# A change to a kernel

A Trainium2 kernel in raw Bass. Each change is traced through the code before it is run; then its result is given, and at the end why.

## The inputs

From the reference program:

~~~python
D_MODEL = 2048
BATCH = 1
SEQ = 256
DEPTH = 1
DEC_BATCH = 8
DEC_SEQ = 4
PAST_LEN = 256
PAGE_SIZE = 128
GDN_HEADS = 8
GDN_DK = 128
GDN_DV = 128
GDN_CONV = 4
GDN_CHUNK = 64
GDN_QK_W = GDN_HEADS * GDN_DK
GDN_V_W = GDN_HEADS * GDN_DV
DSA_HEADS = 8
DSA_KV_HEADS = 2
DSA_HEAD_DIM = 128
IDX_HEADS = 8
IDX_DIM = 64
IDX_SCALE = IDX_HEADS ** -0.5 * IDX_DIM ** -0.5
DSA_TOPK = 256
Q_BLOCK = 128
ROPE_THETA = 500000.0
ROPE_FRACTION = 4
D_FF = 5632
FFN_CONV = 3
NORM_EPS = 1e-6
kernel_name = "hybrid_gdn_dsa_convffn_decode_step"
~~~

The reference program's inputs, by name, type and shape:

~~~text
x_prompt: float32 [1, 256, 2048]
x_sample: float32 [8, 4, 2048]
c_prompt: float32 [1, 2048]
c_sample: float32 [8, 2048]
cache_k: float32 [1, 20, 128, 2, 128]
cache_v: float32 [1, 20, 128, 2, 128]
cache_idx_k: float32 [1, 20, 128, 64]
page_table: int32 [8, 2]
state_gdn: float32 [1, 8, 8, 128, 128]
state_gdn_conv: float32 [1, 8, 3, 3072]
state_ffn_conv: float32 [1, 8, 2, 11264]
w_ada: float32 [1, 2048, 12288]
b_ada: float32 [1, 12288]
g_norm1: float32 [1, 2048]
w_in: float32 [1, 2048, 10328]
w_gdn_conv: float32 [1, 4, 3072]
a_log: float32 [1, 8]
dt_bias: float32 [1, 8]
g_gdn_norm: float32 [1, 128]
w_gdn_out: float32 [1, 1024, 2048]
w_dsa_out: float32 [1, 1024, 2048]
w_o: float32 [1, 2048, 2048]
g_norm2: float32 [1, 2048]
w_up: float32 [1, 2048, 11264]
w_ffn_conv: float32 [1, 3, 11264]
b_ffn_conv: float32 [1, 11264]
w_down: float32 [1, 5632, 2048]
g_final: float32 [2048]
~~~

## The kernel

This version passes the check below. Parts that the changes do not touch are left out, as marked.

~~~python
from contextlib import ExitStack
import numpy as np
import concourse.bass as bass
from concourse import mybir
P = 128
D_MODEL, SEQ, DB, TS = 2048, 256, 8, 4
PAGE, PAST, NPOOL = 128, 256, 20
H, DK, CONV = 8, 128, 4
QH, KV, HD = 8, 2, 128
IH, ID = 8, 64
D_FF, FCONV = 5632, 3
ROPE_THETA, EPS = 500000.0, 1e-6
NS = DB * TS
N = SEQ + NS
NC = 1 + DB
NCP = NC + NC % 2
KT = D_MODEL // P
KS, CT = 4, 2
SLOT = KS * CT * P
RAW, RAW_A = 8, 4
RING, RING_A = 4, 2
QKV_T, Z_T, DSA_T = 3 * H, H, 16
FT = D_FF // P
FC = 4
NCH = FT // FC
HB = 4
LV = 7
L_S = PAST + TS
TOPK_P, TOPK_S = min(256, SEQ // 4), min(256, L_S // 4)
IDX_SCALE = IH ** -0.5 * ID ** -0.5
NEG_MASK, NEG_TAKEN, BIG = -2.0e38, -3.0e38, 1.0e30
HI_S = (CONV - 1) * DB
HI_F = (FCONV - 1) * DB
V_BADA = 0
V_G1 = V_BADA + 6 * KT
V_G2 = V_G1 + KT
V_GF = V_G2 + KT
V_WC = V_GF + KT
V_WF = V_WC + CONV * QKV_T
V_BF = V_WF + FCONV * 2 * FT
V_GN = V_BF + 2 * FT
V_ALL = V_GN + 1
PHASES = [("ada1", 2 * KT // CT * (KT // KS)), ("small", KT // KS), ("qkv", QKV_T // CT * (KT // KS)), ("z", Z_T // CT * (KT // KS)),
# ... lines 44 to 46 left out
BASE = {}
_b = 0
for _n, _c in PHASES:
    BASE[_n] = _b
    _b += _c
NSLOTS = _b
SUPERS = ((0, 4), (4, 4), (8, 3))
# ... lines 54 to 60 left out
def ffn_slots():
    per, up_of = 4 * (KT // KS) + KT // CT, (0, KT // KS, 2 * (KT // KS) + KT // CT, 3 * (KT // KS) + KT // CT)
    out = []
    for first, count in SUPERS:
        for c in range(first, first + count):
            for q in range(4):
                at = BASE["ffn"] + (q * (KT // KS) if c == 0 else per * c - KT // CT + up_of[q])
                out += [at + k for k in range(KT // KS)]
        for m in range(KT // CT):
            for c in range(first, first + count):
                out.append(BASE["last"] + m if c == NCH - 1 else BASE["ffn"] + per * c + 3 * KT // CT + m)
    return out
# ... lines 73 to 125 left out
CONST_SIZE = {"ident": P, "ones": P, "incl": P, "lev": LV * P, "smask": 4 * NS, "maskb": DB * NS,
              "bcol": DB, "rope": 4 * N, "rotm": 2 * P, "causal": 2 * SEQ, "causal_s": L_S,
              "sel": H, "fold": NCP, "eps": 1, "one": 1}
def decoder_step(nc, A, O):
    f32, f32r, i32 = mybir.dt.float32, mybir.dt.float32r, mybir.dt.int32
    ALU, ACT, AX = mybir.AluOpType, mybir.ActivationFunctionType, mybir.AxisListType
    ds = bass.ds
    ctx = ExitStack()
    with ctx:
        base0 = ((nc.sbuf_base + 31) // 32) * 32
        class Place:
            def __init__(self, at):
                self.at = at
            def take(self, name, shape, dt=f32):
                size = 4 * int(np.prod(shape[1:]))
                t = nc.alloc_sbuf_tensor_at(name, shape, dt, offset=self.at)
                self.at += (size + 31) // 32 * 32
                return t
# ... lines 144 to 158 left out
        ada = fixed.take("ada", [P, 6 * KT, NC])
        cact = fixed.take("cact", [P, KT, 2, NCP], f32r)
        ptab = fixed.take("ptab", [1, DB * (PAST // PAGE)], i32)
        heads_v = fixed.take("heads_v", [H, 2])
        cond_t = Place(fixed.at).take("cond_t", [2 * NCP, CT * P])
        rsb = fixed.take("rsb", [P, N])
        h_hi = fixed.take("h_hi", [P, KT, N], f32r)
        h_lo = fixed.take("h_lo", [P, KT, N], f32r)
        rest_a = Place(fixed.at).take("rest_a", [P, RAW_A, KS, CT * P], f32r)
        raw_a = fixed.take("raw_a", [P, RAW_A, KS, CT * P])
        hi_a = fixed.take("hi_a", [P, RING_A, KS, CT * P], f32r)
        ring_at = fixed.at
        hi_b = fixed.take("hi_b", [P, RING - RING_A, KS, CT * P], f32r)
        rest_b = Place(fixed.at).take("rest_b", [P, RAW - RAW_A, KS, CT * P], f32r)
        raw_b = fixed.take("raw_b", [P, RAW - RAW_A, KS, CT * P])
        raw = [raw_a[:, r, :, :] for r in range(RAW_A)] + [raw_b[:, r, :, :] for r in range(RAW - RAW_A)]
        rest = [rest_a[:, r, :, :] for r in range(RAW_A)] + [rest_b[:, r, :, :] for r in range(RAW - RAW_A)]
        w_hi = [hi_a[:, q, :, :] for q in range(RING_A)] + [hi_b[:, q, :, :] for q in range(RING - RING_A)]
        rest_at = fixed.at
        pl = Place(rest_at)
# ... lines 179 to 199 left out
        sm_t = ip.take("sm_t", [H, 2, N])
        assert ip.at <= qkv_at
        np_ = Place(qkv_at)
        sq = np_.take("sq", [P, 2, N])
        ht = np_.take("ht", [P, HB, N])
        hf = np_.take("hf", [P, HB, N])
        amul = np_.take("amul", [P, KT, NC])
        c_f = np_.take("c_f", [P, KT, NCP])
        gp = Place(ring_at)
        gc_t = gp.take("gc_t", [P, 3, H])
# ... lines 210 to 242 left out
        o_b = gq.take("o_b", [P, N])
        assert gp.at <= rest_at
        dp = Place(ring_at)
        v_c = dp.take("v_c", [P, DB, PAST // PAGE, KV * HD])
# ... lines 247 to 249 left out
        kt_c = dq_.take("kt_c", [P, DB, KV, L_S])
        assert dq_.at <= dsa_at
        dr = Place(dp.at)
        sc_p = dr.take("sc_p", [P, 2, SEQ])
# ... lines 254 to 259 left out
        vtok_s = dr.take("vtok_s", [P, KV * HD])
        assert dr.at <= rest_at, (dr.at, rest_at)
        dt_ = Place(tail_at)
        iqm = dt_.take("iqm", [P, IH, DB // 2, NS])
# ... lines 264 to 269 left out
        bias_p = dw.take("bias_p", [P, P + SEQ])
        assert dw.at <= tail_at
        du = Place(dsa_at + 12 * N * 4)
        dt2 = Place(tail_at)
        rtmp = dt2.take("rtmp", [P, N])
        q_m = dt2.take("q_m", [P, DB, NS])
        p_tm = dt2.take("p_tm", [P, 2, DB, NS])
        assert dt2.at <= tail_at + 4 * 4 * DB * NS + 4 * 2 * L_S
        q_r = du.take("q_r", [P, N])
        s_p = du.take("s_p", [P, P + SEQ])
        s_s = du.take("s_s", [NS, L_S])
        stat = du.take("stat", [P, 4, 3])
        assert du.at <= dsa_at + DSA_T * N * 4
        p_t = dt_.take("p_t", [P, 3, P])
        pn = dt_.take("pn", [NS, NS])
# ... lines 285 to 303 left out
        for q_ in (pl, gq, dt_, mp, fp, fh):
            assert q_.at <= nc.sbuf_usable_end, (q_.at, nc.sbuf_usable_end)
        bank = [ctx.enter_context(nc.psum_tensor(f"bank{i}", [P, 512], f32)) for i in range(8)]
        def sem(name):
            return ctx.enter_context(nc.semaphore(name))
        raw_in = [sem(f"raw_in{i}") for i in range(RAW)]
        raw_free = [sem(f"raw_free{i}") for i in range(RAW)]
        hi_ready = sem("hi_ready")
        lo_ready, lo_dve = sem("lo_ready"), sem("lo_dve")
        ring_free = sem("ring_free")
        cond_cp = sem("cond_cp")
        cond_done = sem("cond_done")
# ... lines 316 to 324 left out
        G = {n: sem("gdn_" + n) for n in (
            "sq ssq rowm bc nrm br qk gram kt e d t1 t1t x xs dt t kss ra rt rs u us kend qkd sa S1 ks ssm rb sb o "
            "sin spout ssout dve").split()}
        X = {n: sem("dsa_" + n) for n in (
# ... lines 329 to 336 left out
        gbase = {}
        for name, groups, sets in (("ada1", 2 * KT // CT, 2), ("small", 1, 1), ("qkv", QKV_T // CT, 2), ("z", Z_T // CT, 2),
                                   ("dsa", DSA_T // CT, 2), ("ada2", 4 * KT // CT, 1),
                                   ("out", 4 * (KT // CT), 4), ("wo", KT // CT, 3),
                                   ("up0", 16, 2), ("dn0", 8, 2), ("up1", 16, 2), ("dn1", 8, 2), ("up2", 12, 2), ("dn2", 8, 2)):
            gbase[name] = list(used)
            for s_ in range(sets):
                used[s_] += (groups - s_ + sets - 1) // sets
        def grp(name, sets, g, i=0, per=0):
            return g % sets, gbase[name][g % sets] + g // sets + i * (per // sets)
        stretches, uses = [], [0] * RAW
        for first, end, size in ((0, BASE["ada2"], RAW), (BASE["ada2"], BASE["out"], RAW_A), (BASE["out"], NSLOTS, RAW)):
            stretches.append((first, end, size, list(uses)))
            for s_ in range(end - first):
                uses[s_ % size] += 1
        def raw_at(name, j, i=0, per=0):
            s_ = BASE[name] + j
            first, _, size, before = next(t for t in stretches if t[0] <= s_ < t[1])
            return (s_ - first) % size, before[(s_ - first) % size] + (s_ - first) // size + i * (per // size)
        def wait_group(eng, name, g, i=0, per=0):
            if name == "out":
                j, per_j = 12 * (g // 4) + (3, 7, 9, 11)[g % 4], 3 * per
            elif name[:2] == "dn":
                k = SUPERS[int(name[2])][1]
                j, per_j = k * g + k - 1, k * per
            else:
                j, per_j = 4 * g + 3, 4 * per
            r, use = raw_at(name, j, i, per_j)
            eng.wait_ge(raw_free[r], use + 2)
        GA, XA = 3, 1
        assert (GA * H + XA * QH) * CT == 4 * KT
        def split_at(name, j, i=0, per=0):
            s_ = BASE[name] + j
            return s_ % (RING_A if BASE["ada2"] <= s_ < BASE["out"] else RING), s_ + i * per
        LO_DVE = BASE["small"] // 2
        block = ctx.enter_context(nc.Block())
        @block.sync
        def _(sp):
            def load(r, use, slot):
                sp.wait_ge(raw_free[r], use + 1)
                sp.dma_start(raw[r].rearrange("p k c -> p (k c)"),
                             A["stream"][ds(slot, 1), :, :].rearrange("s p n -> (s p) n")).then_inc(raw_in[r], 16)
            def load_one(r, use, at):
                sp.wait_ge(raw_free[r], use + 1)
                sp.dma_start(raw[r].rearrange("p k c -> p (k c)"), A["stream"][at, :, :]).then_inc(raw_in[r], 16)
            for n, (first, end, size, before) in enumerate(stretches):
                peel = 0
                if n == 2:
                    for r in range(size):
                        if r == RAW_A:
                            sp.wait_ge(X["end"], QH)
                        load(r, before[r], first + r)
                    peel = 1
                    end = BASE["ffn"]
                loops = (end - first) // size
                with sp.Fori(peel, loops) as i:
                    for r in range(size):
                        load(r, i + before[r], i * size + (first + r))
                for r in range(end - first - loops * size):
                    load(r, before[r] + loops, first + loops * size + r)
            for j, at in enumerate(ffn_slots()):
                r, use = raw_at("ffn", j)
                load_one(r, use, at)
            for part in range(4):
                k0, k1 = part * KT // 4, (part + 1) * KT // 4
                sp.wait_ge(y_ready, k1 // 2)
                sp.dma_start(O["y"][:, k0 * N:k1 * N], x[:, k0:k1, :].rearrange("p k n -> p (k n)")).then_inc(out_done, 16)
            sp.wait_ge(out_done, 16 * (7 + 4))
            sp.wait_ge(G["spout"], 16 * (H + 1))
            sp.wait_ge(G["ssout"], 16 * (H + 1))
        @block.gpsimd
        def _(pool):
            for r in range(RAW):
                pool.sem_inc(raw_free[r], 1)
            pool.sem_inc(ring_free, RING)
            pool.sem_inc(sq_used, 2)
            pool.sem_inc(h_lo_ready, HB)
            def lo(name, j, i=0, per=0):
                r, _ = raw_at(name, j, i, per)
                q, cnt = split_at(name, j, i, per)
                pool.wait_ge(hi_ready, cnt + 1)
                nc.gpsimd.tensor_tensor(rest[r], raw[r], w_hi[q].bitcast(f32), ALU.subtract).then_inc(lo_ready, 1)
            def h_rest(base):
                with pool.Fori(0, KT // HB) as i:
                    for s_ in range(HB):
                        pool.wait_ge(h_hi_ready, i * HB + base + s_ + 1)
                        k = i * HB + s_
                        nc.gpsimd.tensor_tensor(h_lo[:, ds(k, 1), :].rearrange("p k n -> p (k n)"), hf[:, s_, :],
                                                h_hi[:, ds(k, 1), :].rearrange("p k n -> p (k n)").bitcast(f32),
                                                ALU.subtract).then_inc(h_lo_ready, 1)
            def run(name, first, count, per):
                with pool.Fori(0, count // per) as i:
                    for j in range(per):
                        lo(name, first + j, i, per)
            pool.wait_ge(c_ready, 1)
            nc.gpsimd.tensor_tensor(cact[:, :, 1, :], c_f[:, :, :], cact[:, :, 0, :].bitcast(f32), ALU.subtract).then_inc(c_ready, 1)
            with pool.Fori(0, LO_DVE // 4) as i:
                for j in range(0, 8, 2):
                    lo("ada1", j, i, 8)
            for j in range(RING):
                lo("small", j)
            h_rest(0)
            run("qkv", 0, BASE["ada2"] - BASE["qkv"], 8)
            run("ada2", 0, BASE["out"] - BASE["ada2"], 8)
            run("out", 0, BASE["ffn"] - BASE["out"], 8)
            for j in range(RING):
                lo("ffn", j)
            h_rest(KT)
            for j in range(RING, 8):
                lo("ffn", j)
            run("ffn", 8, NSLOTS - BASE["ffn"] - 8, 8)
        @block.scalar
        def _(act):
            A_ = nc.scalar.activation
            act.sem_inc(conv_used, 2)
            for g_ in range(4):
                act.sem_inc(grp_free[g_], 1)
            act.dma_start(c_f[:, :, :].rearrange("p k n -> p (k n)"), A["c"]).then_inc(c_in, 16)
            act.dma_start(consts[:, :], A["consts"]).then_inc(const_in, 16)
            act.dma_start(vec[:, :], A["vec"]).then_inc(const_in, 16)
            act.dma_start(heads_v[:, :], A["heads_v"]).then_inc(const_in, 16)
            act.dma_start(x[:, :, :].rearrange("p k n -> p (k n)"), A["x"]).then_inc(x_in, 16)
            act.dma_start(ptab[:, :], A["ptab"]).then_inc(X["load"], 16)
            def hi(name, j, i=0, per=0):
                r, use = raw_at(name, j, i, per)
                q, cnt = split_at(name, j, i, per)
                act.wait_ge(raw_in[r], use * 16 + 16)
                act.wait_ge(ring_free, cnt + 1 + (RING - RING_A if name == "ada2" else 0))
                A_(w_hi[q], raw[r], ACT.Copy).then_inc(hi_ready, 1)
            act.wait_ge(c_in, 16)
            A_(c_f[:, :, :], c_f[:, :, :], ACT.Silu)
            act.drain()
            A_(cact[:, :, 0, :], c_f[:, :, :], ACT.Copy).then_inc(c_ready, 1)
            def squares_of(n, i, s_, tile_done=None, before=0):
                if tile_done is not None:
                    act.wait_ge(tile_done, i * 2 + (before + s_ + 1))
                act.wait_ge(sq_used, i * 2 + n * KT + s_ + 1)
                A_(sq[:, s_, :], x[:, ds(i * 2 + s_, 1), :].rearrange("p k n -> p (k n)"),
                   ACT.Square).then_inc(sq_ready, 1)
            def rms(n):
                act.wait_ge(ssq_ready, n + 1)
                if n == 0:
                    act.wait_ge(cond_done, KT)
                A_(rsb[:, :], bank[7][:, 0:N], ACT.Ln, bias=eps_c, scale=1.0 / D_MODEL)
                act.drain()
                A_(rsb[:, :], rsb[:, :], ACT.Exp, scale=-0.5).then_inc(rs_ready, 1)
            def h_round(base):
                with act.Fori(0, KT // HB) as i:
                    for s_ in range(HB):
                        act.wait_ge(h_t, i * HB + base + s_ + 1)
                        A_(h_hi[:, ds(i * HB + s_, 1), :].rearrange("p k n -> p (k n)"), hf[:, s_, :],
                           ACT.Copy).then_inc(h_hi_ready, 1)
            with act.Fori(0, KT // 2) as i:
                for s_ in range(2):
                    for j in range(4):
                        hi("ada1", 4 * s_ + j, i, 8)
                    act.wait_ge(x_in, 16)
                    squares_of(0, i, s_)
            act.wait_ge(const_in, 48)
            rms(0)
            for j in range(KT // KS):
                hi("small", j)
            h_round(0)
            act.wait_ge(h_t, KT)
            act.dma_start(cst[:, :, 0:HI_S], A["gdn_hist"].rearrange("p (t n) -> p t n", t=QKV_T)).then_inc(const_in, 16)
            LA = 4
            def silu_tiles(g, i=0, per=0):
                for c in range(CT):
                    n = g * CT + c
                    t = i * (per * CT) + n
                    act.wait_ge(conv_y, t + 1)
                    A_(qkv[:, ds(t, 1), :].rearrange("p k n -> p (k n)"), cy[:, c, :],
                       ACT.Silu).then_inc(conv_used, 1)
            for j in range(LA):
                hi("qkv", j)
            with act.Fori(0, 5) as i:
                for j in range(4):
                    hi("qkv", LA + j, i, 8)
                silu_tiles(0, i, 2)
                for j in range(4):
                    hi("qkv", LA + 4 + j, i, 8)
                silu_tiles(1, i, 2)
            for j in range(4):
                hi("qkv", 40 + LA + j)
            silu_tiles(10)
# ... lines 522 to 534 left out
            def z_tiles(g, i=0, per=0):
                bs, _ = grp("z", 2, g)
                wait_group(act, "z", g, i, per)
                for c in range(CT):
                    t = i * (per * CT) + g * CT + c
                    A_(z[:, ds(t, 1), :].rearrange("p k n -> p (k n)"), bank[2 * bs + c][:, 0:N], ACT.Silu)
                act.drain()
                act.sem_inc(grp_free[bs], 1)
# ... lines 543 to 557 left out
            def g_load(h):
                act.dma_start(st_in[:, :, :].rearrange("p b n -> p (b n)"),
                              A["state"][ds(h, 1), :, :].rearrange("h p n -> (h p) n")).then_inc(G["sin"], 16)
# ... lines 561 to 563 left out
            def squares(hr):
                A_(sqb[:, 0, :], qkv[:, ds(hr, 1), :].rearrange("p k n -> p (k n)"), ACT.Square)
                A_(sqb[:, 1, :], qkv[:, ds(hr + H, 1), :].rearrange("p k n -> p (k n)"), ACT.Square).then_inc(G["sq"], 1)
            def norms(n, m):
                act.wait_ge(G["ssq"], n)
                A_(nrm[:, 0, :], bank[2][:, 0:N], ACT.Ln, bias=eps_c)
                A_(nrm[:, 1, :], bank[3][:, 0:N], ACT.Ln, bias=eps_c)
                if m == 3:
                    A_(nrm[:, 2, :], bank[7][:, 0:N], ACT.Ln, bias=eps_c, scale=1.0 / DK)
                act.drain()
                A_(nrm[:, 0:m, :], nrm[:, 0:m, :], ACT.Exp, scale=-0.5).then_inc(G["nrm"], 1)
                act.wait_ge(G["bc"], n)
                for c in range(3):
                    last = A_(br[:, c, :], bank[4 + c][:, 0:N], ACT.Copy)
                last.then_inc(G["br"], 1)
            squares(0)
            norms(1, 2)
# ... lines 581 to 618 left out
            def gather(b, g):
                pid = act.value_load(ptab[0:1, 2 * b + g:2 * b + g + 1], min_val=0, max_val=NPOOL - 1)
                u = ID * (b % 2)
                act.dma_start(ik_c[u:u + ID, b // 2, PAGE * g:PAGE * (g + 1)],
                              A["cik"][ds(pid, 1), :, :].rearrange("s p n -> (s p) n")).then_inc(X["load"], 16)
                act.dma_start(kt_c[:, b, :, PAGE * g:PAGE * (g + 1)],
                              A["ck"][ds(pid, 1), :, :].rearrange("s p (k n) -> (s p) k n", k=KV)).then_inc(X["load"], 16)
                act.dma_start(v_c[:, b, g, :],
                              A["cv"][ds(pid, 1), :, :].rearrange("s p n -> (s p) n")).then_inc(X["load"], 16)
# ... lines 628 to 639 left out
            for n in range(3 * IH):
# ... lines 641 to 643 left out
                if n < 2 * IH:
                    A_(rel[:, n % 2, 0:SEQ], bank[2 + n % 2][:, 0:SEQ], ACT.Relu).then_inc(X["rel"], 1)
                    gather(n // 2, n % 2)
                else:
                    A_(rel[0:NS, n % 2, :], bank[2 + n % 2][0:NS, 0:L_S], ACT.Relu).then_inc(X["rel"], 1)
            act.wait_ge(X["load"], 16 * (1 + 3 * DB * (PAST // PAGE)))
            sc_ = HD ** -0.5
            def sparse_head(h, last):
                j0 = 4 * GA * H
                hi("ada2", j0 + 1, h, 4 * XA)
# ... lines 654 to 661 left out
                hi("ada2", j0 + 3, h, 4 * XA)
                if not last:
                    hi("ada2", j0 + 4, h, 4 * XA)
            with act.Fori(0, QH - 1) as h:
                sparse_head(h, False)
            sparse_head(QH - 1, True)
            def gate_tiles(which, i, g0):
                bs, _ = grp("out", 4, 4 * g0 + which)
                wait_group(act, "out", 4 * g0 + which, i, 8)
                act.wait_ge(mix_done, i * 2 + g0 + 1)
                for c in range(CT):
                    last = A_(sg[:, which, c, :], bank[2 * bs + c][:, 0:N], ACT.Sigmoid)
                last.then_inc(g_sig, 1)
                act.wait_ge(g_sig, (i * 2 + g0) * 2 + which + 1)
                act.sem_inc(grp_free[bs], 1)
# ... lines 677 to 680 left out
            def out_body(i, hold=0):
                for g0 in range(2):
                    for j in range(4):
                        hi("out", LA + 12 * g0 + j, i, 24)
                    gate_tiles(0, i, g0)
                    for j in range(4, 8):
                        hi("out", LA + 12 * g0 + j, i, 24)
                    gate_tiles(1, i, g0)
                    for j in range(8, 12):
                        hi("out", LA + 12 * g0 + j, i, 24)
# ... lines 691 to 697 left out
            for j in range(LA, 32):
                hi("wo", j)
                if j >= 11 and j % 4 == 3:
                    for s_ in range(2):
                        squares_of(1, (j - 11) // 4, s_, x_done)
# ... lines 703 to 709 left out
            AC = ACT.Copy
            def taps(name, g, y, t, i=0, per=0):
                bs, _ = grp(name, 2, g)
                wait_group(act, name, g, i, per)
                for c in range(CT):
                    A_(y[:, c, 0:SEQ], bank[2 * bs + c][:, 0:SEQ], AC, scale=vec[:, ds(t + (c + V_WF + (FCONV - 1) * 2 * FT), 1)])
                for c in range(CT):
                    A_(fpt[:, ds(t + c, 1), :].rearrange("p k n -> p (k n)"), bank[2 * bs + c][:, SEQ - FCONV + 1:SEQ], AC)
                    last = A_(ftl[:, ds(t + c, 1), :].rearrange("p k n -> p (k n)"), bank[2 * bs + c][:, N - HI_F:N], AC)
                last.then_inc(tap_done, 1)
            def silu_pair(p, t):
                act.wait_ge(y_done, p + 1)
                act.wait_ge(act_done, p + 1)
                for c in range(CT):
                    last = A_(bank[4 + c][:, 0:N], y_g[:, c, :], ACT.Silu, bias=vec[:, ds(t + (c + V_BF), 1)])
                last.then_inc(sil_done, 1)
            def act_round(p, at):
                act.wait_ge(act_done, p + 2)
                for c in range(CT):
                    last = A_(act_hi[:, ds(at + c, 1), :].rearrange("p k n -> p (k n)"), bank[6 + c][:, 0:N], AC)
                last.then_inc(act_hi_done, 1)
            for j in range(LA, 8):
                hi("ffn", j)
# ... lines 733 to 752 left out
                        for j in range(8, 16):
                            hi(f"dn{n}", j, i, 8)
            act.wait_ge(tap_done, 4 * NCH)
            act.dma_start(O["ffn_tail_s"], ftl[:, :, :].rearrange("p t n -> p (t n)")).then_inc(out_done, 16)
            act.dma_start(O["ffn_tail_p"], fpt[:, :, :].rearrange("p t n -> p (t n)")).then_inc(out_done, 16)
            k = SUPERS[-1][1]
            for m in range(KT // CT):
                for j in range(8 if m == 0 else 7 + k * m, min(7 + k * m + k, k * KT // CT)):
                    hi("dn2", j)
                act.wait_ge(down_done, (len(SUPERS) - 1) * (KT // CT) + m + 1)
                for s_ in range(CT):
                    squares_of(2, m, s_)
            rms(2)
        @block.vector
        def _(dve):
            V = nc.vector
            T_, S_, STT, CP = V.tensor_tensor, V.tensor_scalar, V.scalar_tensor_tensor, V.tensor_copy
            row = lambda a: a.rearrange("p k n -> p (k n)")
            def cond_copy(name, g, sets, i=0, per=0):
                wait_group(dve, name, g, i, per)
                CP(cond_t[:, :], bank[2 * (g % sets)][0:2 * NCP, 0:CT * P]).then_inc(cond_cp, 1)
            def cond_bias(name, g, sets, i=0, per=0):
                n0 = g + (2 * KT // CT if name == "ada2" else 0)
                dve.wait_ge(cond_done, i * per + (n0 + 1))
                t = i * (per * CT) + n0 * CT
                T_(ada[:, ds(t, CT), :], bank[2 * (g % sets) + 1][:, 0:CT * NCP].rearrange("p (c n) -> p c n", c=CT)[:, :, 0:NC],
                   vec[:, ds(t + V_BADA, CT)].unsqueeze(2).to_broadcast([P, CT, NC]), ALU.add).then_inc(grp_free[g % sets], 1)
            dve.sem_inc(mix_done, 1)
            def ada1_pair(first, i=0):
                for g in (first, first + 1):
                    for j in (4 * g + 1, 4 * g + 3):
                        r, _ = raw_at("ada1", j, i, 8)
                        q, n = split_at("ada1", j, i, 8)
                        dve.wait_ge(hi_ready, n + 1)
                        T_(rest[r], raw[r], w_hi[q].bitcast(f32), ALU.subtract).then_inc(lo_dve, 1)
                        if j % 4 == 1 and g > 0:
                            cond_bias("ada1", g - 1, 2, i, 2)
                    cond_copy("ada1", g, 2, i, 2)
                    if g == 0:
                        dve.wait_ge(const_in, 48)
            dve.sem_inc(cond_cp, 2)
            ada1_pair(0)
            with dve.Fori(0, KT // CT - 2) as i:
                ada1_pair(2, i)
            ada1_pair(KT - 2)
            cond_bias("ada1", KT - 1, 2)
            dve.wait_ge(x_in, 16)
            dve.drain()
            def scale_shift(n, sub):
                gcol = V_G1 if n == 0 else V_G2
                g_b = vec[:, gcol:gcol + KT].unsqueeze(2).to_broadcast([P, KT, NC])
                STT(amul[:, :, :], ada[:, (3 * sub + 1) * KT:(3 * sub + 2) * KT, :], 1.0, g_b, ALU.add, ALU.mult)
                dve.drain()
                dve.wait_ge(rs_ready, n + 1)
                with dve.Fori(0, KT // HB) as i:
                    for s_ in range(HB):
                        k = i * HB + s_
                        T_(ht[:, s_, :], row(x[:, ds(k, 1), :]), rsb[:, :], ALU.mult)
                    dve.drain()
                    for s_ in range(HB):
                        k = i * HB + s_
                        dve.wait_ge(h_lo_ready, i * HB + n * KT + s_ + 1)
                        am, sh = row(amul[:, ds(k, 1), :]), row(ada[:, ds(k + 3 * sub * KT, 1), :])
                        S_(hf[:, s_, 0:SEQ], ht[:, s_, 0:SEQ], am[:, 0:1], sh[:, 0:1], ALU.mult, ALU.add)
                        T_(ht[:, s_, SEQ:].rearrange("p (t b) -> p t b", b=DB), ht[:, s_, SEQ:].rearrange("p (t b) -> p t b", b=DB),
                           am[:, 1:NC].unsqueeze(1).to_broadcast([P, TS, DB]), ALU.mult)
                    dve.drain()
# ... lines 820 to 829 left out
            def conv(psum, c, src, y, st, tile, tap0, taps, hist, ntile, keep):
# ... lines 831 to 833 left out
                for w_ in range(taps):
# ... lines 835 to 837 left out
                    if w_ == 0:
                        S_(y[:, c, 0:SEQ], sp_, wc, None, ALU.mult)
                        S_(y[:, c, SEQ:], ss_, wc, None, ALU.mult)
                        CP(row(keep[:, ds(tile, 1), :]), src[:, c, SEQ:SEQ + taps - 1])
                    else:
                        STT(y[:, c, 0:SEQ], sp_, wc, y[:, c, 0:SEQ], ALU.mult, ALU.add)
                        last = STT(y[:, c, SEQ:], ss_, wc, y[:, c, SEQ:], ALU.mult, ALU.add)
                    if w_ < taps - 1:
                        dve.drain()
                return last
            bs, _ = grp("small", 1, 0)
            wait_group(dve, "small", 0)
            CP(ikk[:, :], bank[0][:, 0:N])
            CP(sm_a[:, :], bank[1][0:H, 0:N])
# ... lines 852 to 883 left out
            for c in range(2):
                S_(rows[:, 3, c * P:(c + 1) * P], rows[:, 0, c * P:(c + 1) * P], rows[:, 0, (c + 1) * P - 1:(c + 1) * P], None, ALU.subtract)
            T_(rows[:, 3, SEQ:].rearrange("p (t b) -> p t b", b=DB), rows[:, 0, SEQ:].rearrange("p (t b) -> p t b", b=DB),
               rows[:, 0, N - DB:N].unsqueeze(1).to_broadcast([H, TS, DB]), ALU.subtract).then_inc(row_dve, 1)
            with dve.Fori(0, 4) as i:
                for g in range(2):
                    bs, _ = grp("dsa", 2, g)
                    wait_group(dve, "dsa", g, i, 2)
                    for c in range(CT):
                        last = CP(row(dsa[:, ds(i * 4 + 2 * g + c, 1), :]), bank[2 * bs + c][:, 0:N])
                    dve.drain()
                    dve.sem_inc(grp_free[bs], 1)
# ... lines 896 to 900 left out
            def head_rows(hr):
                S_(rows_m[:, :, :], rows[:, 0:3, :], sel[0:H, ds(hr, 1)], None, ALU.mult).then_inc(G["rowm"], 1)
            def head_qk(hr, n):
                dve.wait_ge(G["nrm"], n)
                STT(qk[:, 0, :], row(qkv[:, ds(hr, 1), :]), DK ** -0.5, nrm[:, 0, :], ALU.mult, ALU.mult)
                T_(qk[:, 1, :], row(qkv[:, ds(hr + H, 1), :]), nrm[:, 1, :], ALU.mult).then_inc(G["qk"], 1)
# ... lines 907 to 910 left out
            with dve.Fori(0, H) as h:
                v_h = row(qkv[:, ds(h + 2 * H, 1), :])
                def level_mask(l):
                    T_(bt_p[:, l % 2, :, :], at_p[:, :, :], lev[:, l, :].unsqueeze(1).to_broadcast([P, 2, P]), ALU.mult)
                dve.wait_ge(G["br"], h + 1)
                for c in range(2):
                    S_(e_p[:, c, :], br[:, 0, c * P:(c + 1) * P], gc_t[:, c, ds(h, 1)], 0.0, ALU.subtract, ALU.min)
                S_(e_s[:, :], br[0:NS, 0, SEQ:], gc_t[0:NS, 2, ds(h, 1)], 0.0, ALU.subtract, ALU.min)
                dve.drain()
                dve.sem_inc(G["e"], 1)
# ... lines 921 to 936 left out
                dve.drain()
                T_(tt[:, 0:2, :], ident.unsqueeze(1).to_broadcast([P, 2, P]), tt[:, 0:2, :], ALU.subtract)
                T_(tt_s[:, 0, :], ident[0:NS, 0:NS], tt_s[:, 0, :], ALU.subtract)
                dve.drain()
                dve.sem_inc(G["t1"], 1)
# ... lines 942 to 948 left out
                for l in range(1, LV):
                    if l < LV - 1:
                        level_mask(l + 1)
                    if l == 1:
# ... lines 953 to 956 left out
                        dve.drain()
                        T_(r_ts[:, :], v_h[:, SEQ:], r_ts[:, :], ALU.subtract)
                    if l == 2:
                        T_(r_ts[:, :], r_ts[:, :], br[:, 1, SEQ:], ALU.mult)
# ... lines 961 to 974 left out
                    if l == 5:
                        cond_bias("ada2", 0, 1, h, GA)
                    dve.wait_ge(G["dt"], h * (LV - 1) + l)
                    w_ = 4 if l < LV - 1 else 2
                    tv = tt[:, 0:w_, :].rearrange("p c n -> p (c n)")
                    T_(tv, tv, bank[5][:, 0:w_ * P], ALU.subtract)
                    if l == 1:
                        T_(tt_s[:, 0, :], tt_s[:, 0, :], bank[3][0:NS, 0:NS], ALU.subtract)
                    dve.drain()
                    dve.sem_inc(G["t"], 1)
# ... lines 985 to 992 left out
                dve.drain()
                T_(r_t[:, :], v_h[:, P:2 * P], r_t[:, :], ALU.subtract)
                dve.drain()
                T_(r_t[:, :], r_t[:, :], br[:, 1, P:2 * P], ALU.mult)
                dve.drain()
                dve.sem_inc(G["rb"], 1)
                for m, bk in enumerate((5, 7)):
                    dve.wait_ge(G["ssm"], h * 2 + m + 1)
                    so = st_out[:, 4 * m:4 * m + 4, :].rearrange("p b n -> p (b n)")
                    T_(so, so, bank[bk][:, :], ALU.add)
                cond_bias("ada2", 1, 1, h, GA)
                dve.wait_ge(G["sb"], h + 1)
                CP(o_b[:, 0:SEQ], bank[2][:, 0:SEQ])
# ... lines 1006 to 1062 left out
            def take_eight(r, which):
                for s_, w_, t8 in which:
                    V.max(out=t8, in_=w_ if r else s_)
                dve.drain()
                for s_, w_, t8 in which:
                    V.match_replace(out=w_, in_to_replace=t8, in_values=w_ if r else s_, imm_value=NEG_TAKEN)
                dve.drain()
# ... lines 1070 to 1081 left out
            for r in range(max(IH, TOPK_P // 8)):
                if r < TOPK_P // 8:
                    take_eight(r, sets[0:2])
                if r < IH:
                    accumulate(2 * IH + r)
            T_(sc_s[:, :], sc_s[:, :], causal_s[0:NS, :], ALU.min)
            dve.drain()
            for r in range(TOPK_P // 8):
                take_eight(r, sets[2:3])
            s_, w_, t8 = sets[2]
            V.max(out=t8, in_=w_)
            dve.drain()
# ... lines 1094 to 1110 left out
            def turn_q(hr, n):
                dve.wait_ge(X["rotq"], n)
                T_(rtmp[:, :], bank[2][:, 0:N], rope[:, 1, :], ALU.mult)
                T_(q_r[:, :], row(dsa[:, ds(hr, 1), :]), rope[:, 0, :], ALU.mult)
                dve.drain()
                T_(q_r[:, :], q_r[:, :], rtmp[:, :], ALU.add)
                dve.drain()
                T_(q_m[:, :, :], q_r[:, SEQ:].unsqueeze(1).to_broadcast([P, DB, NS]), maskb, ALU.mult)
                dve.drain()
                dve.sem_inc(X["q"], 1)
            turn_q(0, 1)
            with dve.Fori(0, QH) as h:
# ... lines 1123 to 1157 left out
                dve.drain()
                T_(row(do_lo[:, ds(h, 1), :]), bank[5][:, 0:N], row(do_hi[:, ds(h, 1), :]).bitcast(f32), ALU.subtract)
                dve.drain()
                cond_bias("ada2", GA * H, 1, h, XA)
                dve.sem_inc(X["end"], 1)
            dve.wait_ge(out_done, 16 * 5)
            with dve.Fori(0, 4) as i:
                for g0 in range(2):
                    for which in range(2):
# ... lines 1167 to 1169 left out
                        for c in range(CT):
                            T_(mt[:, c, :] if which == 0 else sg[:, 1, c, :], bank[2 * bs + c][:, 0:N], sg[:, which, c, :], ALU.mult)
                        dve.drain()
                        dve.sem_inc(grp_free[bs], 1)
# ... lines 1174 to 1179 left out
                    for c in range(CT):
                        k = i * 4 + 2 * g0 + c
                        T_(row(mix_lo[:, ds(k, 1), :]), mt[:, c, :], row(mix[:, ds(k, 1), :]).bitcast(f32), ALU.subtract)
                    dve.drain()
                    dve.sem_inc(mix_done, 1)
# ... lines 1185 to 1240 left out
            def up_pair(name, half, first, i):
# ... lines 1242 to 1249 left out
                for c in range(CT):
                    last = STT(bank[6 + c][:, 0:N], y_v[:, c, :], vec[:, ds(t + (c + FT + V_BF), 1)], bank[4 + c][:, 0:N], ALU.add, ALU.mult)
                dve.drain()
                dve.sem_inc(act_done, 1)
                dve.wait_ge(act_hi_done, p + 2)
                for c in range(CT):
                    T_(row(act_lo[:, ds(at + c, 1), :]), bank[6 + c][:, 0:N], row(act_hi[:, ds(at + c, 1), :]).bitcast(f32), ALU.subtract)
                dve.drain()
                dve.sem_inc(act_ready, 1)
            for n, (first, count) in enumerate(SUPERS):
                with dve.Fori(0, count) as i:
                    for half in range(2):
                        up_pair(f"up{n}", half, first, i)
                for m in range(KT // CT):
                    bs, _ = grp(f"dn{n}", 2, m)
                    wait_group(dve, f"dn{n}", m)
                    residual(bs, 2 * m, 5 * KT)
                    dve.sem_inc(grp_free[bs], 1)
                    dve.sem_inc(down_done, 1)
            dve.wait_ge(rs_ready, 3)
            with dve.Fori(0, KT // 2) as i:
                for s_ in range(2):
                    k = i * 2 + s_
                    xt = row(x[:, ds(k, 1), :])
                    last = STT(xt, xt, vec[:, ds(k + V_GF, 1)], rsb[:, :], ALU.mult, ALU.mult)
                dve.drain()
                dve.sem_inc(y_ready, 1)
        @block.tensor
        def _(pe):
            MM = nc.tensor.matmul
            row = lambda a: a.rearrange("p k n -> p (k n)")
            def tr(out, in_, n):
                return nc.tensor.transpose(out, in_, ident[0:n, 0:n])
            def wait_rest(name, j, i, per):
                _, cnt = split_at(name, j, i, per)
                if name != "ada1":
                    pe.wait_ge(lo_ready, cnt + (1 - LO_DVE))
                elif j % 2 == 0:
                    pe.wait_ge(lo_ready, i * (per // 2) + (j // 2 + 1))
                else:
                    pe.wait_ge(lo_dve, i * (per // 2) + (j // 2 + 1))
            def cond(name, g, sets, s_, i=0, per=0):
                j = 4 * g + s_
                if s_ == 0:
                    n0 = g + (2 * KT // CT if name == "ada2" else 0)
                    pe.wait_ge(cond_cp, i * per + (n0 + 3 - sets))
                r, _ = raw_at(name, j, i, 4 * per)
                q, n = split_at(name, j, i, 4 * per)
                out = bank[2 * (g % sets)]
                pe.wait_ge(hi_ready, n + 1)
                for k in range(KS):
                    MM(out[0:2 * NCP, 0:CT * P], cact[:, s_ * KS + k, :, :].rearrange("p m n -> p (m n)"), w_hi[q][:, k, :],
                       start=(s_ == 0 and k == 0), stop=False)
                wait_rest(name, j, i, 4 * per)
                for k in range(KS):
                    last = MM(out[0:NCP, 0:CT * P], cact[:, s_ * KS + k, 0, :], rest[r][:, k, :],
                              start=False, stop=(s_ * KS + k == KT - 1))
                    if k == 0:
                        last.then_inc(ring_free, 1)
                last.then_inc(raw_free[r], 1)
            def turn(name, g, sets, i=0, per=0):
                n0 = g + (2 * KT // CT if name == "ada2" else 0)
                bs, cnt = grp(name, sets, g, i, per)
                pe.wait_ge(cond_cp, i * per + (n0 + 3))
                pe.wait_ge(grp_free[bs], cnt + 1)
                for c in range(CT):
                    last = MM(bank[2 * bs + 1][:, c * NCP:(c + 1) * NCP], cond_t[:, c * P:(c + 1) * P],
                              cv["fold"][0:2 * NCP, :], start=True, stop=True)
                last.then_inc(cond_done, 1)
            def slot(name, j, hi_of, lo_of, banks, first, last_, i=0, per=0):
                r, _ = raw_at(name, j, i, per)
                q, cnt = split_at(name, j, i, per)
                pe.wait_ge(hi_ready, cnt + 1)
                for k in range(KS):
                    for c in range(CT):
                        w_ = w_hi[q][:, k, c * P:(c + 1) * P]
                        MM(banks[c][:, 0:N], w_, hi_of(k), start=(first and k == 0), stop=False)
                        ins = MM(banks[c][:, 0:N], w_, lo_of(k), start=False, stop=False)
                wait_rest(name, j, i, per)
                for k in range(KS):
                    for c in range(CT):
                        ins = MM(banks[c][:, 0:N], rest[r][:, k, c * P:(c + 1) * P], hi_of(k),
                                 start=False, stop=(last_ and k == KS - 1))
                        if k == 0 and c == 0:
                            ins.then_inc(ring_free, 1)
                ins.then_inc(raw_free[r], 1)
            def group(name, sets, g, j0, nslots, hi_t, lo_t, i=0, per_g=0, per_j=0, norm=None, chunk=None):
                bs, cnt = grp(name, sets, g, i, per_g)
                banks = (bank[2 * bs], bank[2 * bs + 1])
                pe.wait_ge(grp_free[bs], cnt + 1)
                for s_ in range(nslots):
                    if norm is not None:
                        pe.wait_ge(h_lo_ready, norm * KT + HB + (s_ + 1) * KS)
                        pe.wait_ge(h_hi_ready, norm * KT + (s_ + 1) * KS)
                    if chunk is not None:
                        pe.wait_ge(act_ready, 2 * (chunk + s_) + 2)
                    slot(name, j0 + s_, lambda k: hi_t(s_ * KS + k), lambda k: lo_t(s_ * KS + k), banks,
                         s_ == 0, s_ == nslots - 1, i, per_j)
            hh, hl = (lambda k: h_hi[:, k, :]), (lambda k: h_lo[:, k, :])
            def norm_part(n, s_, i=0):
                pe.wait_ge(sq_ready, 2 * i + (n * KT + s_ + 1))
                MM(bank[7][:, 0:N], ones, sq[:, s_ % 2, :], start=(s_ == 0), stop=(s_ == KT - 1)).then_inc(sq_used, 1)
            def norm_end(n):
                pe.wait_ge(sq_used, (n + 1) * KT + 2)
                pe.sem_inc(ssq_ready, 1)
            pe.wait_ge(c_ready, 2)
            def ada1_pair(first, i=0):
                for g in (first, first + 1):
                    for s_ in range(KT // KS):
                        cond("ada1", g, 2, s_, i, 2)
                        if s_ == 1 and g > 0:
                            turn("ada1", g - 1, 2, i, 2)
                    if g == 0:
                        pe.wait_ge(const_in, 48)
                    norm_part(0, g, i)
# ... lines 1365 to 1367 left out
            ada1_pair(KT - 2)
            turn("ada1", KT - 1, 2)
            norm_end(0)
            group("small", 1, 0, 0, 4, hh, hl, norm=0)
            with pe.Fori(0, 6) as i:
                for g in range(2):
# ... lines 1374 to 1381 left out
            for g in (DSA_T // CT - 2, DSA_T // CT - 1):
                bs, cnt = grp("dsa", 2, g)
                pe.wait_ge(grp_free[bs], cnt + 2)
            for m, bk in ((0, 2), (3, 3)):
                for c in range(3):
                    w_ = P if c < 2 else NS
                    ins = tr(bank[bk][0:w_, c * H:(c + 1) * H], rows[:, m, c * P:c * P + w_], H)
            ins.then_inc(row_tr, 1)
            def head_sums(n, last_o):
                pe.wait_ge(G["rowm"], n)
                pe.wait_ge(G["sq"], n)
                if last_o:
                    MM(bank[7][:, 0:N], ones, sqb[:, 2, :], start=True, stop=True)
                MM(bank[2][:, 0:N], ones, sqb[:, 0, :], start=True, stop=True)
                MM(bank[3][:, 0:N], ones, sqb[:, 1, :], start=True, stop=True).then_inc(G["ssq"], 1)
                for m in range(3):
                    ins = MM(bank[4 + m][:, 0:N], ones[0:H, :], rows_m[:, m, :], start=True, stop=True)
                ins.then_inc(G["bc"], 1)
            head_sums(1, False)
            with pe.Fori(0, H) as h:
                def fill(n):
                    cond("ada2", n // 4, 1, n % 4, h, GA)
# ... lines 1404 to 1425 left out
                for l in range(1, LV):
                    pe.wait_ge(G["t"], h * LV + l)
                    for c in range(2):
                        if l == 1 and c == 1:
                            MM(bank[4][0:NS, 2 * P:2 * P + NS], bt_s[:, :], tt_s[:, 1, :], start=True, stop=True)
                        ins = MM(bank[4][:, c * P:(c + 1) * P], bt_p[:, l % 2, c, :], tt[:, 2 + c, :], start=True, stop=True)
# ... lines 1432 to 1436 left out
                    for c in range(2):
                        if l == 1 and c == 1:
                            MM(bank[3][0:NS, 0:NS], x_s[:, :], tt_s[:, 0, :], start=True, stop=True)
                        ins = MM(bank[5][:, c * P:(c + 1) * P], x_p[:, c, :], tt[:, c, :], start=True, stop=True)
# ... lines 1441 to 1458 left out
                def sample_states(m):
                    for b in range(4):
                        ins = MM(bank[(5, 7)[m]][:, b * P:(b + 1) * P], kmask[:, 4 * m + b, :], u_s[:, :], start=True, stop=True)
                    ins.then_inc(G["ssm"], 1)
# ... lines 1463 to 1469 left out
                MM(bank[6][:, 0:P], tt[:, 1, :], r_p[:, :], start=True, stop=True).then_inc(G["u"], 1)
                MM(bank[2][:, P:2 * P], st_p[:, :], qdec[:, :], start=True, stop=False)
                pe.wait_ge(G["us"], h * 2 + 2)
                MM(bank[3][:, 0:P], kend[:, 1, :], u_p[:, :], start=True, stop=True)
                MM(bank[2][:, P:2 * P], u_p[:, :], qkd_p[:, 1, :], start=False, stop=True).then_inc(G["sb"], 1)
                head_sums(h + 2, True)
                fill(10)
# ... lines 1477 to 1490 left out
            for c in range(3):
                w_ = P if c < 2 else NS
                ins = tr(bank[6][0:w_, c * IH:(c + 1) * IH], sm_iw[:, c * P:c * P + w_], IH)
            ins.then_inc(X["vt"], 1)
            pe.wait_ge(X["rotd"], len(turned))
            for n in range(3 * IH):
# ... lines 1497 to 1500 left out
                if n < 2 * IH:
                    c = n // IH
                    ins = MM(bank[2 + n % 2][:, 0:SEQ], dsa[pr, 12 + h_ // 2, c * P:(c + 1) * P], ikk[pr, 0:SEQ], start=True, stop=True)
                else:
                    if n == 2 * IH:
                        pe.wait_ge(X["newk"], 1)
# ... lines 1507 to 1511 left out
            with pe.Fori(0, QH) as h:
                def fill(n):
                    cond("ada2", GA * H, 1, n, h, XA)
# ... lines 1515 to 1540 left out
                for g in range(2):
                    for b in range(DB):
                        MM(bank[2][0:NS, 0:P], p_tm[:, g, b, :], v_c[:, b, g, ds(kv * HD, HD)], start=(g == 0 and b == 0), stop=False)
                MM(bank[2][0:NS, 0:P], pn_t[:, :], vtok_s[:, ds(kv * HD, HD)], start=False, stop=True).then_inc(X["o"], 1)
                fill(2)
                fill(3)
# ... lines 1547 to 1594 left out
def slots_of(w, tiles):
    k, c = w.shape
    a = w.reshape(k // (KS * P), KS, P, c // (CT * P), CT * P)
    return a.transpose(3, 0, 2, 1, 4).reshape(c // (CT * P), k // (KS * P), P, SLOT)
def feature_major(a):
    t, f = a.shape
    return np.ascontiguousarray(a.reshape(t, f // P, P).transpose(2, 1, 0))
def columns(v):
    return v.reshape(-1, P).T
def kernel(**inputs):
    import concourse.bacc as bacc
    from concourse.bass_utils import run_bass_kernel_spmd
    I = {k: np.asarray(v) for k, v in inputs.items()}
# ... lines 1608 to 1611 left out
    small = np.concatenate([ik_w, ik_w, pad(a_w, 32), pad(b_w, 32), pad(iw_w, 64)], 1)
# ... lines 1613 to 1634 left out
    A = {
# ... lines 1636 to 1656 left out
    for name, a in A.items():
        a = np.ascontiguousarray(a)
        arrays[f"in_{name}"] = a
        aps[name] = nc.dram_tensor(f"in_{name}", a.shape, mybir.dt.from_np(a.dtype), kind="ExternalInput").ap()
    for name, shape in outs.items():
        oaps[name] = nc.dram_tensor(f"out_{name}", shape, mybir.dt.float32, kind="ExternalOutput").ap()
# ... lines 1663 to 1665 left out
    def tokens(a, tiles):
        return a.reshape(-1, tiles, N).transpose(2, 1, 0).reshape(N, -1)
    def split(a):
        return a[:SEQ], a[SEQ:].reshape(TS, DB, -1).transpose(1, 0, 2)
    def tails(a, n_cols):
        t = a.reshape(P, -1, n_cols)
        return t.transpose(2, 1, 0).reshape(n_cols, -1)
# ... lines 1673 to 1687 left out
~~~

## The check

Each version is built for the chip and then run in the instruction-level simulator with its race detector on. The run must end, and the outputs must be finite and agree with the reference within bounds. A version can fail by a data race, a semaphore race, a deadlock, NaN or inf, wrong values, a read of memory that it has not written, or a refusal by the build. The simulator fills memory that was never written with NaN and refuses most reads of bytes that still belong to an earlier tile.

## Change 1, to the kernel above

~~~diff
--- before.py
+++ after.py
@@ -366,9 +366,15 @@
         GA, XA = 3, 1
         assert (GA * H + XA * QH) * CT == 4 * KT
         def split_at(name, j, i=0, per=0):
+            if name == "ada1":
+                assert j % 4 < 3 and per % 4 == 0
+                k = j // 4 * 3 + j % 4
+                return k % RING, k + i * (per // 4 * 3)
             s_ = BASE[name] + j
-            return s_ % (RING_A if BASE["ada2"] <= s_ < BASE["out"] else RING), s_ + i * per
-        LO_DVE = BASE["small"] // 2
+            return s_ % (RING_A if BASE["ada2"] <= s_ < BASE["out"] else RING), s_ - WHOLE + i * per
+        WHOLE = BASE["small"] // 4
+        LO_DVE = BASE["small"] // 4
+        assert (BASE["small"] - WHOLE) % RING == 0
         block = ctx.enter_context(nc.Block())
         @block.sync
         def _(sp):
@@ -430,7 +436,7 @@
                         lo(name, first + j, i, per)
             pool.wait_ge(c_ready, 1)
             nc.gpsimd.tensor_tensor(cact[:, :, 1, :], c_f[:, :, :], cact[:, :, 0, :].bitcast(f32), ALU.subtract).then_inc(c_ready, 1)
-            with pool.Fori(0, LO_DVE // 4) as i:
+            with pool.Fori(0, BASE["small"] // 8) as i:
                 for j in range(0, 8, 2):
                     lo("ada1", j, i, 8)
             for j in range(RING):
@@ -488,7 +494,7 @@
                            ACT.Copy).then_inc(h_hi_ready, 1)
             with act.Fori(0, KT // 2) as i:
                 for s_ in range(2):
-                    for j in range(4):
+                    for j in range(3):
                         hi("ada1", 4 * s_ + j, i, 8)
                     act.wait_ge(x_in, 16)
                     squares_of(0, i, s_)
@@ -780,13 +786,12 @@
             dve.sem_inc(mix_done, 1)
             def ada1_pair(first, i=0):
                 for g in (first, first + 1):
-                    for j in (4 * g + 1, 4 * g + 3):
-                        r, _ = raw_at("ada1", j, i, 8)
-                        q, n = split_at("ada1", j, i, 8)
-                        dve.wait_ge(hi_ready, n + 1)
-                        T_(rest[r], raw[r], w_hi[q].bitcast(f32), ALU.subtract).then_inc(lo_dve, 1)
-                        if j % 4 == 1 and g > 0:
-                            cond_bias("ada1", g - 1, 2, i, 2)
+                    r, _ = raw_at("ada1", 4 * g + 1, i, 8)
+                    q, n = split_at("ada1", 4 * g + 1, i, 8)
+                    dve.wait_ge(hi_ready, n + 1)
+                    T_(rest[r], raw[r], w_hi[q].bitcast(f32), ALU.subtract).then_inc(lo_dve, 1)
+                    if g > 0:
+                        cond_bias("ada1", g - 1, 2, i, 2)
                     cond_copy("ada1", g, 2, i, 2)
                     if g == 0:
                         dve.wait_ge(const_in, 48)
@@ -1287,15 +1292,22 @@
                 elif j % 2 == 0:
                     pe.wait_ge(lo_ready, i * (per // 2) + (j // 2 + 1))
                 else:
-                    pe.wait_ge(lo_dve, i * (per // 2) + (j // 2 + 1))
+                    pe.wait_ge(lo_dve, i * (per // 4) + (j // 4 + 1))
             def cond(name, g, sets, s_, i=0, per=0):
                 j = 4 * g + s_
                 if s_ == 0:
                     n0 = g + (2 * KT // CT if name == "ada2" else 0)
                     pe.wait_ge(cond_cp, i * per + (n0 + 3 - sets))
-                r, _ = raw_at(name, j, i, 4 * per)
+                r, use = raw_at(name, j, i, 4 * per)
+                out = bank[2 * (g % sets)]
+                if name == "ada1" and s_ == 3:
+                    pe.wait_ge(raw_in[r], use * 16 + 16)
+                    for k in range(KS):
+                        last = MM(out[0:NCP, 0:CT * P], c_f[:, s_ * KS + k, :], raw[r][:, k, :],
+                                  start=False, stop=(s_ * KS + k == KT - 1))
+                    last.then_inc(raw_free[r], 1)
+                    return
                 q, n = split_at(name, j, i, 4 * per)
-                out = bank[2 * (g % sets)]
                 pe.wait_ge(hi_ready, n + 1)
                 for k in range(KS):
                     MM(out[0:2 * NCP, 0:CT * P], cact[:, s_ * KS + k, :, :].rearrange("p m n -> p (m n)"), w_hi[q][:, k, :],
~~~

### Trace

1. Hunks in order.
   - `split_at`: for "ada1" it renumbers the slots three per group, returning `k % RING` and `k + i * (per // 4 * 3)`. Other names lose `WHOLE` from the count. `LO_DVE` becomes `BASE["small"] // 4`, and an assert is added.
   - Pool: the Fori bound is now `BASE["small"] // 8`; it touches `rest`, `w_hi` and `lo_ready`.
   - Scalar: three `hi` calls per ada1 group instead of four; `w_hi`, `hi_ready`, `ring_free`.
   - Vector: one subtraction per group (j = 4g+1) instead of two; `lo_dve`.
   - Tensor, `wait_rest`: the `lo_dve` target uses `per // 4` and `j // 4 + 1`.
   - Tensor, `cond`: for s_ == 3 it waits on `raw_in[r]`, multiplies `c_f` by `raw[r]` into bank 0 or 2, increments `raw_free[r]` and returns.

2. Build checks. `BASE["small"]` is 2*16//2*4 = 64, so WHOLE = 16 and LO_DVE = 16. The assert gives (64-16) % 4 = 0. Callers of `split_at("ada1", ...)` pass j%4 in 0, 1, 2: `hi` has `range(3)`, Pool has 0, 2, 4, 6, Vector has 4g+1, and `cond` returns before its call for s_ == 3. `per` is 8. `WHOLE` is assigned before any call. These asserts hold.

3. Are the new operands legal and written? `c_f` is f32 [P, KT, NCP], `raw[r]` is f32, and the moving operand is 256 wide. The output is 10 partitions by 256 fp32 (1 KiB), which fits one bank. The group's start matmul covered rows 0:20, so rows 0:10 have their bits set and the new matmuls add. `c_f` is written by Silu, then `act.drain()`, then the Copy that raises `c_ready`; PE waits for `c_ready` 2. In `np_`, `c_f` has its own place beside `sq`, `ht`, `hf` and `amul`. The printed writer of `qkv` is `silu_tiles`, which follows ada1. This access closes.

4. Is raw slot 3 or 7 protected? For g=0, j=3 gives r=3, use 0, and a wait for 16. For g=2 with i=0, j=11 gives r=3, use 1, and a wait for 32. For g=14, j=59 gives r=3, use 7, and a wait for 128. `rest` aliases `raw`, but nobody subtracts into the fourth slot now. The refill waits for `raw_free[r]` at use+1, raised by the last new matmul. `wait_group` uses the same slot 4g+3 and waits use+2, and that increment still comes. Nothing is lost here.

5. Counts after ada1. The hi count is 16 groups * 3 = 48; "small" j=0 has s_ = 64, cnt = 48, and q = 0. Pool does 8*4 = 32 ada1 subtractions, and "small" needs `lo_ready` of 48+1-16 = 33, which is the first small subtraction. `lo_dve` for g=2, i=0 needs 3, for g=15 it needs 16, and Vector makes 16. `ring_free` gets one increment per hi slot from `if k == 0: last.then_inc(ring_free, 1)`. The totals agree, so no deadlock is seen in the counts.

6. Does the ring index follow the count inside the loops? `q` is a Python number, `k % RING`, while the count gains `i * (per // 4 * 3)` = 6i. The ring has 4 places, and 6 is not a multiple of 4. Before the change the step was 8, which was.
   - Scalar loops i from 0 with j = 0,1,2,4,5,6, so k = 0..5 and q = 0,1,2,3,0,1.
   - At i=0 it writes counts 0..5 to places 0,1,2,3,0,1.
   - At i=1 it writes counts 6..11 to places 0,1,2,3,0,1 again. At i=7 counts 42..47 go to 0,1,2,3,0,1.

7. What do the readers use? Vector has the first pair at `ada1_pair(0)` and then `ada1_pair(2, i)`. Group 2's j=9 has k=7, so q=3 with a wait for `hi_ready` 8, but count 7 was written to place 1 by Scalar. On PE the printed last call is `ada1_pair(KT - 2)`; its first call and its middle lines are left out. The last call has g=14, j=56, k=42, q=2, but Scalar put count 42 in place 0. Vector's last call has j=57, k=43, q=3, against Scalar's place 1. The sides disagree in both loops and straight calls.

8. Is a reuse ordered? Scalar's count 6 (i=1, j=0) writes `w_hi[0]` after waiting `ring_free` at 7. With 4 initial credits this means three releases: counts 0, 1, 2. The previous holder of place 0 is count 4 (g=1, s_=1, j=5), read by PE's first matmuls in `ada1_pair(0)` and by Vector's subtraction. Its release would make `ring_free` 9. Could another wait on Scalar order it? `squares_of(0, 0, 1)` waits `sq_used` 2, satisfied by the initial 2, and `x_in` concerns only x. `raw_in[0]` for use 1 waits 32, and that load needs `raw_free[0]` 2, which PE raises after count 0. None reaches count 4.

9. So Scalar may overwrite `w_hi[0]` for count 6 while PE and Vector still have to read count 4 there. Count 7 likewise goes to `w_hi[1]` after `ring_free` 8 (count 3 released), while Pool and PE read count 5 there. The Trainium skill's overview says engines run in parallel and synchronise only through semaphores, so nothing else orders the pair.

10. Remaining places. The drop of `cond_bias` from the old inner test to `if g > 0` keeps one call per group, before `cond_copy`; PE's `turn` for g-1 still comes at s_ == 1. The ada2 hunk only shifts counts by 16, matched in `hi_ready` and `ring_free`. These hold.

11. Weighing. The ring index is unsynchronised with the count from the second Scalar trip on. Two consequences follow: an unordered overwrite of `w_hi[0]`, present on every schedule as a missing order, and readers taking wrong places, giving wrong ada values. The race is met first, at counts 4 and 6, before any output can be compared. The forecast is a data race on the `w_hi` ring.

Verdict before the run: it fails with a data race (chance of passing: 3 in 100).

### Result

The version failed with a data race.

~~~text
RaceCondition: Single-core race (core 0)
WRITE(hi_a_61) without proper synchronization with prior op READ(hi_a_61) which is DVE instruction #3, but this WRITE is only synchronized with DVE instructions through #1.
Prior Instruction I-4209 : DVE TensorTensor wait:S[hi_ready]>=5 out=[dt.float32r@rest_b_63_set+1024:[[4096, 128], [1, 1024]]] in=[dt.float32@raw_b_64_set+1024:[[4096, 128], [1, 1024]], dt.float32@hi_a_61_set:[[2048, 128], [1, 1024]]] op=AluOpType.subtract  update:S[lo_dve]++1
Current Instruction I-1304 : ACT Activation wait:S[ring_free]>=R[Activation_tmp_1301] out=[dt.float32r@hi_a_61_set:[[2048, 128], [1, 1024]]] in=[dt.float32@raw_a_60_set:[[4096, 128], [1, 1024]], 0, 1, 0] func=ActivationFunctionType.Copy  update:S[hi_ready]++1
~~~

## Trying a fix

Step 8 of the trace found it. The prior DVE read, `hi_ready` 5 with `rest_b` offset 1024, is j=5, count 4, `w_hi[0]`; ACT's write of `hi_a` is count 6 in the same place. Six counts per trip need a ring that divides six.

~~~diff
--- before.py
+++ after.py
@@ -370,5 +370,5 @@
                 assert j % 4 < 3 and per % 4 == 0
                 k = j // 4 * 3 + j % 4
-                return k % RING, k + i * (per // 4 * 3)
+                return 1 + k % (RING - 1), k + i * (per // 4 * 3)
             s_ = BASE[name] + j
             return s_ % (RING_A if BASE["ada2"] <= s_ < BASE["out"] else RING), s_ - WHOLE + i * per
@@ -468,5 +468,5 @@
                 q, cnt = split_at(name, j, i, per)
                 act.wait_ge(raw_in[r], use * 16 + 16)
-                act.wait_ge(ring_free, cnt + 1 + (RING - RING_A if name == "ada2" else 0))
+                act.wait_ge(ring_free, cnt + 1 + (RING - RING_A if name == "ada2" else 1 if name == "ada1" else 0))
                 A_(w_hi[q], raw[r], ACT.Copy).then_inc(hi_ready, 1)
             act.wait_ge(c_in, 16)
~~~

Places 1 to 3 rotate by three, so the step of 6 keeps every engine on one place. Count k reuses the place of k-3, and `ring_free` at k+2 covers its release. In "small", count 48 takes unused place 0, and 49 to 51 follow 45 to 47 under the old wait, so no wait there reaches past ada1 and deadlocks before `h_round`. A fault hidden in the raw matmul or the left-out tensor loop remains the main risk. Chance of passing: 86 in 100.

The patched version passed the check.

The pass confirms that one place index now serves Scalar, Vector, Pool and PE with enough order between them. The patch cures the fault. It gives up one place during ada1, so Scalar may be at most three splits ahead of PE instead of four. The two hunks were not tested apart, and the patched version was not run on a chip. The printed lines show no other place to mend.

## Why change 1 failed

The rule is the code's own ring arithmetic: with the place fixed at trace time, it stays the count modulo the ring only if the counts of one trip are a multiple of the ring, and the wait has to cover the last holder. Before the change the step of 8 on four places met both. A chip would be harmed: the overview page says engines synchronise only through semaphores, and even with lucky timing some readers address another place than Scalar filled.

The trace in hindsight. The forecast was right. Steps 6 and 8 decided it, and their numbers recount correctly. Step 7's second fault is real too: count 42 lies in place 0 for Scalar and in place 2 for the last pair on PE. The patched version lacks it, since 1 + 42 % 3 and 1 + 0 % 3 are both 1.

Step 10 says "The ada2 hunk only shifts counts by 16"; no such hunk exists, and the shift, `s_ - WHOLE`, sits in `split_at` and covers every name except ada1. Step 7 rightly marked PE's middle lines as left out.

The patched version leaves the new `c_f` by `raw` matmul unchanged, so the simulator accepts that access, as step 3 held.

To carry over. When a change alters how many ring slots a loop trip consumes while the place is computed at trace time, check that every engine still names the same place for the same count, and that each writer's wait covers the release of the last holder of that same place. Where the place is meant to be the count modulo the ring size, the count step per trip has to be a multiple of that size.
